# A change to a kernel

A Trainium2 kernel in Tile. Each change is traced through the code before it is run; then its result is given, and at the end why.

## The inputs

From the reference program:

~~~python
D_MODEL = 1024
BATCH = 1
SEQ = 4096
DEPTH = 1
CTX_LEN = 256
GRID_W = 64
D_HGRN = 512
HGRN_HEADS = 4
HGRN_HEAD_DIM = D_HGRN // HGRN_HEADS
HGRN_CHUNK = 64
D_CONV = 512
CONV_WIDTH = 31
D_MIX = D_HGRN + D_CONV
SPLITS = [D_HGRN, 2 * D_HGRN, 3 * D_HGRN, 4 * D_HGRN, 5 * D_HGRN,
          5 * D_HGRN + D_CONV, 5 * D_HGRN + 2 * D_CONV]
D_IN = 5 * D_HGRN + 3 * D_CONV
EPS = 1e-6
kernel_name = "hymba_hgrn2_conformer_dit_block"
_first_inputs = setup_inputs
_narrow_inputs = setup_inputs
_drawn_inputs = setup_inputs
def setup_inputs(seed: int = 0) -> dict:
    key = jax.random.key(seed)
    ks = jax.random.split(key, 20)
    nrm = jax.random.normal
    f32 = jnp.float32
    return {
        "x": nrm(ks[0], (BATCH, SEQ, D_MODEL), f32),
        "c": nrm(ks[1], (BATCH, D_MODEL), f32),
        "ctx": nrm(ks[2], (BATCH, CTX_LEN, D_MODEL), f32),
        "c_ctx": nrm(ks[3], (D_MODEL,), f32),
        "norm_g": 1.0 + 0.02 * nrm(ks[4], (DEPTH, D_MODEL), f32),
        "w_mod": 0.5 * D_MODEL ** -0.5 * nrm(ks[5], (DEPTH, D_MODEL, 3 * D_MODEL), f32),
        "b_mod": 0.02 * nrm(ks[6], (DEPTH, 3 * D_MODEL), f32),
        "w_in": D_MODEL ** -0.5 * nrm(ks[7], (DEPTH, D_MODEL, D_IN), f32),
        "lb_logits": 0.5 * nrm(ks[8], (DEPTH + 1, 2, D_HGRN), f32),
        "hgrn_norm_g": 1.0 + 0.02 * nrm(ks[9], (DEPTH, D_HGRN), f32),
        "conv_w": CONV_WIDTH ** -0.5 * nrm(ks[10], (DEPTH, CONV_WIDTH, D_CONV), f32),
        "conv_b": 0.02 * nrm(ks[11], (DEPTH, D_CONV), f32),
        "conv_ln_g": 1.0 + 0.02 * nrm(ks[12], (DEPTH, D_CONV), f32),
        "conv_ln_b": 0.02 * nrm(ks[13], (DEPTH, D_CONV), f32),
        "w_out": D_MIX ** -0.5 * nrm(ks[14], (DEPTH, D_MIX, D_MODEL), f32),
        "final_norm_g": 1.0 + 0.02 * nrm(ks[15], (D_MODEL,), f32),
    }
def setup_inputs(seed=0):
    import zlib
    import numpy as np
    out = dict(_first_inputs(seed))
    spreads = {}
    factors = {'ctx': 8.0,
     'c_ctx': 8.0,
     'norm_g': 8.0,
     'b_mod': 3.95,
     'hgrn_norm_g': 28.505,
     'conv_b': 24.531,
     'conv_ln_g': 40.192,
     'conv_ln_b': 39.072,
     'final_norm_g': 8.283}
    for name, (base, spread) in spreads.items():
        noise = np.random.default_rng([zlib.crc32(name.encode()), seed]).standard_normal(out[name].shape)
        drawn = base * np.exp(spread * noise) if base else spread * noise
        out[name] = __import__('jax').numpy.asarray(drawn.astype(out[name].dtype))
    for name, factor in factors.items():
        out[name] = (out[name] * factor).astype(out[name].dtype)
    return out
def setup_inputs(seed=0):
    out = dict(_narrow_inputs(seed))
    wider = {'hgrn_norm_g': 4.59, 'conv_ln_g': 4.67, 'conv_ln_b': 4.64, 'final_norm_g': 3.25}
    for name, times in wider.items():
        mean = out[name].mean()
        out[name] = (mean + times * (out[name] - mean)).astype(out[name].dtype)
    return out
def setup_inputs(seed=0):
    import zlib
    import numpy as np
    out = dict(_drawn_inputs(seed))
    spreads = {}
    factors = {}
    for name, (base, spread) in spreads.items():
        noise = np.random.default_rng([zlib.crc32(name.encode()), seed]).standard_normal(out[name].shape)
        drawn = base * np.exp(spread * noise) if base else spread * noise
        out[name] = __import__('jax').numpy.asarray(drawn.astype(out[name].dtype))
    for name, factor in factors.items():
        out[name] = (out[name] * factor).astype(out[name].dtype)
    return out
~~~

## The kernel

This version passes the check below. Parts that the changes do not touch are left out, as marked.

~~~python
from contextlib import ExitStack
import concourse.bass as bass
from concourse import mybir
from concourse._compat import with_exitstack
from concourse.masks import make_identity
F16 = mybir.dt.float16
BF16 = mybir.dt.bfloat16
F32 = mybir.dt.float32
F32R = mybir.dt.float32r
I32 = mybir.dt.int32
U8 = mybir.dt.uint8
AF = mybir.ActivationFunctionType
ALU = mybir.AluOpType
AX = mybir.AxisListType
PSUM = bass.MemoryType.PSUM
DRAM = bass.MemoryType.DRAM
P = 128
D = 1024
KC = D // P
T = 4096
TB = 256
NB = T // TB
CTX = 256
NH = 4
GW = 64
TAPS = 31
HALF = TAPS // 2
H = P // 2
EPS = 1e-6
LEVELS = (1, 2, 4, 8, 16, 32)
PASSES = ((0, 0), (1, 0), (0, 1))
G_Q, G_ZF, G_ZB, G_V, G_GA, G_U, G_UG, G_GB = range(8)
R_C, R_CC = 0, 8
R_NG, R_BM, R_LB, R_HG, R_CB, R_LG, R_LBI = 0, 8, 32, 48, 52, 56, 60
NROW = 64
def merge(*gens):
    runs = []
    for n, g in gens:
        runs.append([0, n, g])
    while runs:
        r = min(runs, key=lambda r: r[0] / r[1])
        try:
            next(r[2])
            r[0] += 1
        except StopIteration:
            runs.remove(r)
def chain(*gs):
    for g in gs:
        yield from g
def part(g, n):
    for _ in range(n):
        next(g)
        yield
def idle(n):
    for _ in range(n):
        yield
def rsqrt(nc, pool, out, v, n, tag, eng=None):
    eng = eng or nc.gpsimd
    y, t, h = out, pool.tile([P, n], F32, tag=tag + "t", name=tag + "t"), v
    nc.vector.tensor_scalar(y.bitcast(I32), v.bitcast(I32), -0.5, float(0x5F3759DF), ALU.mult, ALU.add)
    if n == 1:
        h = pool.tile([P, n], F32, tag=tag + "h", name=tag + "h")
        eng.tensor_scalar(h, v, -0.5, 0.0, ALU.mult, ALU.add)
    for _ in range(3):
        if n == 1:
            eng.tensor_scalar(t, y, y, h, ALU.mult, ALU.mult)
            eng.tensor_scalar(y, t, 1.5, y, ALU.add, ALU.mult)
        else:
            eng.tensor_tensor(t, y, y, ALU.mult)
            eng.tensor_tensor(t, t, v, ALU.mult)
            eng.tensor_scalar(t, t, -0.5, 1.5, ALU.mult, ALU.add)
            eng.tensor_tensor(y, y, t, ALU.mult)
def fap(t, off, dims):
    return bass.AP(t.tensor, t.offset + off, [list(t.ap[0])] + [list(d) for d in dims])
# ... lines 75 to 78 left out
):
    nc = tc.nc
    x, cx, out = x[0], cx[0], out[0]
    w_mod, w_in, w_out, conv_w = w_mod[0], w_in[0], w_out[0], conv_w[0]
    cp = ctx.enter_context(tc.tile_pool(name="cp", bufs=1))
    sm = ctx.enter_context(tc.tile_pool(name="sm", bufs=2))
    dr = ctx.enter_context(tc.tile_pool(name="dr", bufs=1, space=DRAM))
    ps_pr = ctx.enter_context(tc.tile_pool(name="ps_pr", bufs=2, space=PSUM))
    ps_tr = ctx.enter_context(tc.tile_pool(name="ps_tr", bufs=2, space=PSUM))
    ps_lv = ctx.enter_context(tc.tile_pool(name="ps_lv", bufs=2, space=PSUM))
    ps_o = ctx.enter_context(tc.tile_pool(name="ps_o", bufs=2, space=PSUM))
    def const(shape, dt=F32, name=None):
        return cp.tile(shape, dt, tag=name, name=name)
    ident = const([P, P], name="ident")
# ... lines 93 to 95 left out
    vec = const([P, NROW], name="vec")
# ... lines 97 to 101 left out
    gv = const([P, 2, KC], name="gv")
    shv = const([P, 2, KC], name="shv")
    ra = const([P, 2], name="ra")
    es = const([P, 2, 8], name="es")
    aTd = [dr.tile([P, 2, KC, TB], F16, tag=f"aTd{b}", name=f"aTd{b}") for b in range(NB)]
    opd = [dr.tile([P, NH * P], F32, tag=f"opd{g}", name=f"opd{g}") for g in range(T // P)]
    qbd = [dr.tile([P, NH * P], F32, tag=f"qbd{g}", name=f"qbd{g}") for g in range(T // P)]
    ubd = [dr.tile([P, NH * P], F32, tag=f"ubd{g}", name=f"ubd{g}") for g in range(T // P)]
    yrd = [dr.tile([P, 2, TB], F32, tag=f"yrd{b}", name=f"yrd{b}") for b in range(NB)]
    gud = [dr.tile([P, 2, TB], F32, tag=f"gud{b}", name=f"gud{b}") for b in range(NB)]
    gtd = dr.tile([P, D], F32, tag="gtd", name="gtd")
    w2d = {g: [dr.tile([P, 2, 2 * 512], F16, tag=f"w2d{g}_{i}", name=f"w2d{g}_{i}") for i in range(4)] for g in (G_GA, G_GB)}
    wod = [[dr.tile([P, KC, 512], F32, tag=f"wod{i}_{n}", name=f"wod{i}_{n}") for n in range(2)] for i in range(2)]
    def exponent(out_s, out_r, ssq):
        e = sm.tile([P, 2], F32, tag="expo", name="expo")[:, 0 : ssq.shape[1]]
        nc.vector.tensor_scalar(e, ssq, 2.0 ** -80, None, ALU.max)
        ei = e.bitcast(I32)
        nc.vector.tensor_scalar(ei, ei, 24, 23, ALU.logical_shift_right, ALU.logical_shift_left)
        nc.vector.tensor_scalar(out_r, e, 2.0 ** 64, None, ALU.mult)
        nc.vector.reciprocal(out_s, out_r)
        nc.vector.tensor_scalar(out_s, out_s, 2.0 ** 14, None, ALU.mult)
    sc2 = const([P, KC, 2], name="sc2")
    rwall = const([P, 8, 2], name="rwall")
    def group_scale(ssq, g):
        with tc.high_priority():
            tot = sm.tile([P, 1], F32, tag="tot", name="tot")
            nc.vector.tensor_reduce(tot, ssq, AX.X, ALU.add)
            pb = ps_lv.tile([P, 512], F32, tag="lv", name="pb")
            nc.tensor.matmul(pb[:, 0:1], ones, tot, start=True, stop=True)
            rw = rwall[:, g, :]
            tot2 = sm.tile([P, 1], F32, tag="tot2", name="tot2")
            nc.vector.tensor_copy(tot2, pb[:, 0:1])
            exponent(rw[:, 0:1], rw[:, 1:2], tot2)
    def evac_scale(g):
        for i in range(2):
            nc.vector.tensor_scalar(es[:, i, g : g + 1], rwall[:, g, 1:2], ra[:, i : i + 1], 2.0 ** -28, ALU.mult, ALU.mult)
    def split_chunk(hi, lo, st, g, dve=False):
        rw = rwall[:, g, 0:1]
        if dve:
            nc.vector.tensor_scalar(hi, st, rw, None, ALU.mult)
        else:
            nc.scalar.activation(hi, st, AF.Copy, scale=rw)
        nc.vector.scalar_tensor_tensor(lo, st, rw, hi, ALU.mult, ALU.subtract)
    def win_rows(g, k, n):
        return w_in[k * P : (k + n) * P, 512 * g : 512 * g + 512].rearrange("(k p) n -> p k n", p=P)
    wp = ctx.enter_context(tc.tile_pool(name="wp", bufs=1))
    e1 = ctx.enter_context(tc.tile_pool(name="e1", bufs=1))
    with ExitStack() as s1:
        W = {g: wp.tile([P, 2, KC, 512], F16, tag=f"w{g}", name=f"w{g}") for g in (G_ZF, G_V, G_U, G_UG)}
        pair = wp.tile([P, 2, 2, KC, 512], F16, tag="pair", name="pair")
        W[G_ZB], W[G_Q] = pair[:, 0], pair[:, 1]
        m1 = s1.enter_context(tc.tile_pool(name="m1", bufs=1))
        marks = {"sig": []}
        def after(ins):
            return tc.issue_after(ins.ins)
        def prep(src, r0, which, aT, spread=False):
            xt, ssq = [], sm.tile([P, 2], F32, tag="xssq", name="xssq")
            for i in range(2):
                t = e1.tile([P, D], F32, tag="xt", name="xt", bufs=3)
                nc.sync.dma_start(t, src[r0 + i * P : r0 + (i + 1) * P, :])
                xt.append(t)
            for i in range(2):
                junk = e1.tile([P, D], BF16, tag="junk", name="junk")
                nc.scalar.activation(junk, xt[i], AF.Square, accum_out=ssq[:, i : i + 1])
            yield
            r = sm.tile([P, 2], F32, tag="xr", name="xr")
            nc.vector.tensor_scalar(ssq, ssq, 1.0 / D, EPS, ALU.mult, ALU.add)
            rsqrt(nc, sm, r, ssq, 2, "xr")
            for i in range(2):
                nc.vector.tensor_scalar(xt[i], xt[i], r[:, i : i + 1], None, ALU.mult)
            yield
            for hf in range(2):
                if spread and hf:
                    A = e1.tile([P, 4, TB], F32, tag="f", name="A2", bufs=2)
                else:
                    A = e1.tile([P, 4, TB], F32, tag="A", name="A")
                for k2 in range(2):
                    if spread and hf:
                        ps = ps_o.tile([P, 2, TB], F32, tag="o", name="ps_x")
                    else:
                        ps = ps_tr.tile([P, 2, TB], F32, tag="tr", name="ps_x")
                    for kk in range(2):
                        k = hf * 4 + k2 * 2 + kk
                        for i in range(2):
                            nc.tensor.transpose(ps[:, kk, i * P : (i + 1) * P], xt[i][:, k * P : (k + 1) * P], ident)
                    for kk in range(2):
                        k = hf * 4 + k2 * 2 + kk
                        nc.scalar.activation(A[:, k2 * 2 + kk, :], ps[:, kk, :], AF.Identity,
                                             scale=gv[:, which, k : k + 1], bias=shv[:, which, k : k + 1])
                    yield
                sl = slice(hf * 4, hf * 4 + 4)
                nc.vector.tensor_copy(aT[:, 0, sl, :], A)
                marks["aT"] = nc.vector.tensor_tensor(aT[:, 1, sl, :], A, aT[:, 0, sl, :], ALU.subtract)
                yield
        N_PREP = 8
        def new_aT():
            return e1.tile([P, 2, KC, TB], F16, tag="aT", name="aT", bufs=2)
        def proj_cm(ps, w, aT, ct):
            for j in range(2):
                n = 0
                for wi, ai in PASSES:
                    for k in range(KC):
                        nc.tensor.matmul(ps[:, j, :], w[:, wi, k, (ct + j) * P : (ct + j + 1) * P], aT[:, ai, k, :],
                                         start=n == 0, stop=n == 23)
                        n += 1
                if j == 0:
                    yield
        def proj_v(which, aT, vt, i):
            pv = ps_pr.tile([P, 512], F32, tag="pr", name="pv")
            n = 0
            for wi, ai in PASSES:
                for k in range(KC):
                    nc.tensor.matmul(pv, aT[:, ai, k, i * P : (i + 1) * P], W[G_V][:, wi, k, :], start=n == 0, stop=n == 23)
                    n += 1
                    if n == 12:
                        yield
            nc.scalar.activation(vt, pv, AF.Copy, scale=es[:, which, G_V : G_V + 1])
            yield
        def proj_f(which, aT, fts):
            for d, g in ((0, G_ZF), (1, G_ZB)):
                for ct in (0, 2):
                    ps = ps_pr.tile([P, 2, TB], F32, tag="pr", name="ps_z")
# ... lines 224 to 235 left out
        masks = m1.tile([P, len(LEVELS), H], U8, name="masks")
        s_f = m1.tile([P, NH, P], F32, name="s_f")
        S = 512
        def raw(g):
            return W[g].rearrange("p a k n -> p (a k n)").bitcast(F32).rearrange("p (k n) -> p k n", n=512)
        def new_X():
            return m1.tile([P, 4, S], F32, tag="X", name="X", bufs=2)
        def small_tiles():
            res = []
            for pool, tag, n, bufs in ((m1, "km", 3, 3), (e1, "gu0", 1, 1), (e1, "gu1", 1, 1), (e1, "gu2", 1, 1), (m1, "SC", 2, 2)):
                for _ in range(n):
                    res.append(pool.tile([P, 1, 512], F32, tag=tag, name="raw", bufs=bufs))
            return res
        def load_w(g, parts, k=0):
            for t in parts:
                n = t.shape[1]
                nc.sync.dma_start(t, win_rows(g, k, n))
                k += n
        def halves(t, n=4):
            return [t[:, i : i + n, :] for i in range(0, t.shape[1], n)]
        def scale_w(g, parts):
            ssq = sm.tile([P, 8], F32, tag="ssq", name="ssq")
            k = 0
            for i, t in enumerate(parts):
                n = t.shape[1]
                nc.scalar.activation(W[g].bitcast(BF16)[:, 0, k : k + n, :], t, AF.Square, accum_out=ssq[:, i : i + 1])
                k += n
            group_scale(ssq[:, 0 : len(parts)], g)
        def split_w(g, parts):
            k = 0
            for t in parts:
                n = t.shape[1]
                split_chunk(W[g][:, 0, k : k + n, :], W[g][:, 1, k : k + n, :], t, g, dve=k % 4 == 2)
                k += n
                yield
        rows = m1.tile([NROW, P], F32, tag="sg", name="rows")
        cols = m1.tile([16, P], F32, tag="KT", name="cols")
        cwr = m1.tile([TAPS, 512], F32, tag="yr", name="cwr")
        for r0, src in ((R_C, c[0]), (R_CC, c_ctx)):
            nc.sync.dma_start(cols[r0 : r0 + 8, :], src.rearrange("(r p) -> r p", p=P))
        MOD = (2, 3, 0, 1)
        mod_st = {2: halves(raw(G_UG)), 3: halves(raw(G_U)), 0: halves(raw(G_Q)), 1: [new_X(), new_X()]}
        def load_mod(j, n):
            for i in range(0, KC, n):
                nc.sync.dma_start(mod_st[j][i // 4][:, i % 4 : i % 4 + n, :],
                                  w_mod[i * P : (i + n) * P, 512 * j : 512 * j + 512].rearrange("(k p) n -> p k n", p=P))
        load_mod(2, 4)
        for r0, src in ((R_NG, norm_g[0]), (R_BM, b_mod[0]), (R_LB, lb_logits.rearrange("a b n -> (a b n)")),
                        (R_HG, hgrn_norm_g[0]), (R_CB, conv_b[0]), (R_LG, conv_ln_g[0]), (R_LBI, conv_ln_b[0])):
# ... lines 285 to 296 left out
        pv1 = ps_lv.tile([P, 512], F32, tag="lv", name="pv1")
# ... lines 298 to 303 left out
        pv0 = ps_lv.tile([P, 512], F32, tag="lv", name="pv0")
# ... lines 305 to 310 left out
        pc0 = ps_lv.tile([P, 512], F32, tag="lv", name="pc0")
# ... lines 312 to 315 left out
        for j in MOD:
# ... lines 317 to 320 left out
            pm = ps_pr.tile([P, 512], F32, tag="pr", name="pm")
            for k in range(KC):
                nc.tensor.matmul(pm[0:2, :], sc2[:, k, :], mod_st[j][k // 4][:, k % 4, :], start=k == 0, stop=k == KC - 1)
            with tc.high_priority():
                mr = m1.tile([2, 512], F32, tag="ub", name="mr", bufs=2)
                nc.vector.tensor_copy(mr, pm[0:2, :])
                pt = ps_lv.tile([P, 512], F32, tag="lv", name="pt")
# ... lines 328 to 336 left out
        with tc.high_priority():
# ... lines 338 to 346 left out
            pb0 = ps_lv.tile([P, 512], F32, tag="lv", name="pb0")
# ... lines 348 to 359 left out
        evac_scale(G_ZB)
        with after(marks["aT"]):
            for _ in split_w(G_ZB, raws[G_ZB]):
                pass
        aT0 = new_aT()
        prep_x0 = prep(x, 0, 0, aT0)
        next(prep_x0)
        load_w(G_V, raws[G_V])
        it = e1.tile([P, H], I32, tag="q", name="it", bufs=2)
        ip = e1.tile([P, H], I32, tag="q", name="ip", bufs=2)
# ... lines 370 to 376 left out
        def later_weights():
            for g in (G_V, G_Q, G_UG, G_U):
                if g != G_V:
                    raws[g] = halves(new_X(), 2) + halves(new_X(), 2) if g == G_Q else small_tiles()
                    load_w(g, raws[g])
                i = {G_V: 0, G_Q: 1, G_UG: 2, G_U: 3}[g]
                if i:
                    with after(marks["sig"][i - 1]):
                        scale_w(g, raws[g])
                else:
                    scale_w(g, raws[g])
                evac_scale(g)
                yield from split_w(g, raws[g])
        N_LW = 4 + 4 + 8 + 8
        def new_f(gi):
            return e1.tile([P, 2, NH, P], F32, tag="f", name="f", bufs=2)
        def new_v():
            return m1.tile([P, NH, P], F32, tag="v", name="v", bufs=2)
        def double_f(ft, FL, h):
            n = S // (2 * h)
            if h == 1:
                a = fap(ft, 0, [[S, 2], [2, n]])
                b = fap(ft, 1, [[S, 2], [2, n]])
            else:
                a = fap(FL, flo(h), [[508, 2], [2, n]])
                b = fap(FL, flo(h) + 1, [[508, 2], [2, n]])
            nc.vector.tensor_tensor(fap(FL, flo(2 * h), [[508, 2], [1, n]]), a, b, ALU.mult)
        def flo(h):
            return {2: 0, 4: 256, 8: 384, 16: 448, 32: 480, 64: 496, 128: 504}[h]
        def half(ft, FL, h, b):
            n = S // (2 * h)
            if h == 1:
                return fap(ft, b, [[S, 2], [2, n]])
            return fap(FL, flo(h) + b, [[508, 2], [2, n], [0, h]])
        def xhalf(X, h, b, i0, step, cnt):
            n = S // (2 * h)
            dims = [[step, cnt], [2 * h, n]] + ([[1, h]] if h > 1 else [])
            return fap(X, i0 * S + b * h, dims)
        def keys_to_u(X, vt, d):
            pk = ps_tr.tile([P, NH, P], F32, tag="tr", name="pk")
            for hd in range(NH):
                nc.tensor.transpose(pk[:, hd, :], X[:, 3 * d, hd * P : (hd + 1) * P], ident)
            KT = m1.tile([P, NH, P], F32, tag="KT", name="KT", bufs=1)
            nc.scalar.copy(KT, pk)
            pu = ps_o.tile([P, NH, P], F32, tag="o", name="pu")
            for hd in range(NH):
                nc.tensor.matmul(pu[:, hd, :], KT[:, hd, :], vt[:, hd, :], start=True, stop=True)
            return pu
        def update(state, fcol, pu):
            for hd in range(NH):
                nc.vector.scalar_tensor_tensor(state[:, hd, :], state[:, hd, :], fcol[:, hd : hd + 1], pu[:, hd, :], ALU.mult, ALU.add)
        def new_FL():
            return m1.tile([P, 2, 508], F32, tag="FL", name="FL", bufs=2)
        def context(out_d):
            fc = [new_f(0), new_f(1)]
            yield from proj_f(1, aTc, fc)
            vc = []
            for i in range(2):
                v = new_v()
                yield from proj_v(1, aTc, v.rearrange("p a b -> p (a b)"), i)
                vc.append(v)
            out_d["c"] = (fc, vc)
        N_CTX = 14
        def context_states(fc, vc):
            Xs, FLs = [], []
            for gi in range(2):
                X = new_X()
                nc.vector.tensor_scalar(fap(X, 0, [[3 * S, 2], [1, S]]), fc[gi].rearrange("p d h t -> p d (h t)"), -1.0, 1.0, ALU.mult, ALU.add)
                Xs.append(X)
                FLs.append(new_FL())
            h = 1
            while h < P:
                for gi in range(2):
                    X, FL = Xs[gi], FLs[gi]
                    for d in range(2):
                        n = S // (2 * h)
                        xa = xhalf(X, h, d, 3 * d, S, 1)
                        if h == 1:
                            fa = fap(fc[gi], d * S + (1 - d), [[0, 1], [2, n]])
                        else:
                            fa = fap(FL, d * 508 + flo(h) + (1 - d), [[0, 1], [2, n], [0, h]])
                        nc.vector.tensor_tensor(xa, xa, fa, ALU.mult)
                    double_f(fc[gi], FL, h)
                yield
                h *= 2
            f0, f1 = FLs[0][:, :, 504:508], FLs[1][:, :, 504:508]
            nc.vector.tensor_copy(s_f, keys_to_u(Xs[0], vc[0], 0))
            yield
            nc.vector.tensor_copy(s_b, keys_to_u(Xs[1], vc[1], 1))
            yield
            update(s_f, f1[:, 0, :], keys_to_u(Xs[1], vc[1], 0))
            yield
            update(s_b, f0[:, 1, :], keys_to_u(Xs[0], vc[0], 1))
            yield
        N_CST = 11
        def project_fq(aT, d):
            d["f"] = [new_f(0), new_f(1)]
            yield from proj_f(0, aT, d["f"])
            d["q"] = [e1.tile([P, NH, P], F32, tag="q", name="q", bufs=2) for _ in range(2)]
            for ct in (0, 2):
                ps = ps_pr.tile([P, 2, TB], F32, tag="pr", name="ps_q")
                yield from proj_cm(ps, W[G_Q], aT, ct)
                for gi in range(2):
                    nc.scalar.activation(d["q"][gi][:, ct : ct + 2, :], ps[:, :, gi * P : (gi + 1) * P], AF.Copy, scale=es[:, 0, G_Q : G_Q + 1])
                yield
        N_FQ = 12
        def project_uv(b, aT, d):
            for ct in (0, 2):
                ps = ps_pr.tile([P, 2, TB], F32, tag="pr", name="ps_g")
                yield from proj_cm(ps, W[G_UG], aT, ct)
                sg = m1.tile([P, 2, TB], F32, tag="sg", name="sg")
                nc.scalar.activation(sg, ps, AF.Sigmoid, scale=es[:, 0, G_UG : G_UG + 1])
                yield
                pu = ps_pr.tile([P, 2, TB], F32, tag="pr", name="ps_u")
# ... lines 491 to 493 left out
                else:
                    gu = e1.tile([P, 2, TB], F32, tag=f"gu{(2 * b + ct // 2) % 3}", name="gu")
# ... lines 496 to 506 left out
        N_UV = 12
        def row_conv(b, d):
            gu = d["gu"]
            acc = late["yc"][:, b % 2, 0:2, :] if b == NB - 1 else m1.tile([P, 2, TB], F32, tag="yr", name="yr")
# ... lines 511 to 527 left out
        N_CONV = 2 * TAPS
        def hgrn(b, d):
            fts, Xs, FLs = d["f"], [new_X(), new_X()], [new_FL(), new_FL()]
            SD = m1.tile([P, 2, NH, H], F32, tag="SD", name="SD", bufs=1)
            def scores(keys, queries):
                pl = ps_lv.tile([P, 2, NH, H], F32, tag="lv", name="pl")
                for gi in range(2):
                    for hd in range(NH):
                        for t0 in (0, H):
                            nc.tensor.matmul(pl[t0 : t0 + H, gi, hd, :], keys[gi][:, hd, t0 : t0 + H], queries(gi, hd, t0), start=True, stop=True)
                return pl
            kaps = []
            for gi in range(2):
# ... lines 541 to 546 left out
                kap = m1.tile([P, NH, P], F32, tag="km", name="kap", bufs=3)
# ... lines 548 to 553 left out
            for li, h in enumerate(LEVELS):
                n = S // (2 * h)
                kms = []
                for gi in range(2):
                    km = m1.tile([P, NH, P], F32, tag="km", name="km", bufs=3)
# ... lines 559 to 574 left out
            pl = ps_lv.tile([P, 2, NH, H], F32, tag="lv", name="pl")
            for gi in range(2):
                for hd in range(NH):
                    lo, hi = slice(hd * P, hd * P + H), slice(hd * P + H, hd * P + P)
                    nc.tensor.matmul(pl[0:H, gi, hd, :], Xs[gi][:, 0, lo], Xs[gi][:, 2, hi], start=True, stop=True)
                    nc.tensor.matmul(pl[H:P, gi, hd, :], Xs[gi][:, 3, hi], Xs[gi][:, 1, lo], start=True, stop=True)
            SCs = []
            for gi in range(2):
                f, X, FL, g = fts[gi], Xs[gi], FLs[gi], 2 * b + gi
                SC = m1.tile([P, NH, P], F32, tag="SC", name="SC", bufs=2)
                for t0 in (0, H):
                    nc.scalar.copy(SC[t0 : t0 + H, :, t0 : t0 + H], SD[t0 : t0 + H, gi])
                    nc.scalar.copy(SC[t0 : t0 + H, :, H - t0 : P - t0], pl[t0 : t0 + H, gi])
                SCs.append(SC)
                xa, xb = xhalf(X, h, 0, 0, S, 2), xhalf(X, h, 1, 2, S, 2)
                nc.vector.tensor_tensor(xa, xa, half(f, FL, h, 1), ALU.mult)
                nc.vector.tensor_tensor(xb, xb, half(f, FL, h, 0), ALU.mult)
                double_f(f, FL, h)
                nc.sync.dma_start(qbd[g], X[:, 1, :])
                nc.vector.tensor_copy(fb_all[:, g, :], FL[:, 1, 504:508])
                yield
            for gi in range(2):
                X, FL, SC, v, g = Xs[gi], FLs[gi], SCs[gi], d["v"][gi], 2 * b + gi
                pu = keys_to_u(X, v, 0)
                yield
                po = ps_o.tile([P, NH, P], F32, tag="o", name="po")
# ... lines 601 to 604 left out
                osb = m1.tile([P, NH, P], F32, tag="ub", name="osb", bufs=2)
# ... lines 606 to 609 left out
                ub = m1.tile([P, NH, P], F32, tag="ub", name="ub", bufs=2)
# ... lines 611 to 613 left out
        N_HGRN = 22
        def gate_rows():
            acc = e1.tile([P, D], F32, tag="A", name="gacc")
            for k in range(KC):
                t = e1.tile([P, D], F32, tag="xt", name="wmt", bufs=3)
                nc.sync.dma_start(t, w_mod[k * P : (k + 1) * P, 2 * D : 3 * D])
                if k == 0:
                    nc.vector.tensor_scalar(acc, t, sc2[:, k, 0:1], None, ALU.mult)
                else:
                    nc.vector.scalar_tensor_tensor(acc, t, sc2[:, k, 0:1], acc, ALU.mult, ALU.add)
                yield
            bt = e1.tile([P, D], F32, tag="xt", name="bt", bufs=3)
            nc.sync.dma_start(bt, bass.AP(b_mod.tensor, b_mod.offset + 2 * D, [[0, P], [1, D]]))
            for j in range(2):
                sl = slice(512 * j, 512 * j + 512)
                pg = ps_o.tile([P, 512], F32, tag="o", name="pg")
                nc.tensor.matmul(pg, ones, acc[:, sl], start=True, stop=True)
                nc.vector.tensor_tensor(bt[:, sl], bt[:, sl], pg, ALU.add)
            nc.sync.dma_start(gtd, bt)
            yield
        def scale_w2(g):
            ssq = sm.tile([P, 8], F32, tag="ssq", name="ssq")
            for i in range(4):
                t = e1.tile([P, 2, 512], F32, tag="xt", name="wst", bufs=3)
                nc.sync.dma_start(t, win_rows(g, 2 * i, 2))
                yield
                yield
                junk = e1.tile([P, 2, 512], BF16, tag="junk", name="sqj")
                nc.scalar.activation(junk, t, AF.Square, accum_out=ssq[:, i : i + 1])
                yield
            group_scale(ssq[:, 0:4], g)
            evac_scale(g)
        def split_w2(g, i):
            t = e1.tile([P, 2 * 512], F32, tag="xt", name="wst", bufs=3)
            nc.sync.dma_start(t.rearrange("p (k n) -> p k n", n=512), win_rows(g, 2 * i, 2))
            yield
            hl = e1.tile([P, 2, 2 * 512], F16, tag="A", name="hl")
            split_chunk(hl[:, 0, :], hl[:, 1, :], t, g)
            nc.sync.dma_start(w2d[g][i], hl)
            yield
        def split_wo(k):
            gt = e1.tile([P, D], F32, tag="xt", name="gt", bufs=3)
            nc.sync.dma_start(gt, gtd)
            t = e1.tile([P, D], F32, tag="xt", name="wst", bufs=3)
            nc.sync.dma_start(t, w_out[k * P : (k + 1) * P, :])
            yield
            if k < 4:
                nc.vector.scalar_tensor_tensor(t, t, vec[:, R_HG + k : R_HG + k + 1], gt, ALU.mult, ALU.mult)
            else:
                nc.vector.tensor_tensor(t, t, gt, ALU.mult)
            hi = e1.tile([P, D], F32R, tag="xt", name="hi", bufs=3)
            lo = e1.tile([P, D], F32R, tag="A", name="lo")
            nc.scalar.copy(hi, t)
            nc.vector.tensor_tensor(lo, t, hi.bitcast(F32), ALU.subtract)
            for i, y in ((0, hi), (1, lo)):
                for n in range(2):
                    nc.sync.dma_start(wod[i][n][:, k, :], y[:, 512 * n : 512 * n + 512].bitcast(F32))
            yield
# ... lines 672 to 676 left out
        def load_w2():
            def gate_w(g, old):
                W2[g] = wp.tile([P, 2, KC, 512], F16, tag=f"w{old}", name=f"w2_{g}")
                for i in range(4):
                    nc.sync.dma_start(W2[g][:, :, 2 * i : 2 * i + 2, :].rearrange("p a k n -> p a (k n)"), w2d[g][i])
            def columns(b):
                nc.sync.dma_start(late["gu"][:, :, b * TB : (b + 1) * TB], gud[b])
            gate_w(G_GA, G_ZF)
            yield
            for b in range(NB - 2, NB - 6, -1):
                columns(b)
                yield
            gate_w(G_GB, G_UG)
            yield
            for b in range(NB - 6, -1, -1):
                columns(b)
            yield
            for n, old in ((0, G_U), (1, G_V)):
                W2[0, n] = wp.tile([P, KC, 512], F32R, tag=f"w{old}", name=f"wo0{n}")
                nc.gpsimd.dma_start(W2[0, n], wod[0][n])
                yield
        N_W2 = 9
        blk = [{} for _ in range(NB)]
        aTs = {0: aT0}
        cur = {}
        lw = later_weights()
        merge((N_CTX, context(cur)), (8, part(lw, 8)), (N_PREP, prep_x0))
        aTs[1] = new_aT()
        merge((N_CST, context_states(*cur["c"])), (N_FQ, project_fq(aTs[0], blk[0])), (N_LW - 8, lw), (N_PREP, prep(x, TB, 0, aTs[1])))
        for b in range(NB):
            d = blk[b]
            if b < NB - 1:
                nc.sync.dma_start(aTd[b], aTs[b])
            else:
                late["gu"] = wp.tile([P, 2, T], F32, tag="pair", name="gu_all")
                late["yc"] = e1.tile([P, 2, 4, TB], F32, tag="aT", name="ycs", bufs=2)
# ... lines 713 to 721 left out
            if b in side:
                gens.append((26, chain(*side[b])))
            if b + 2 < NB:
                aTs[b + 2] = new_aT()
                gens.append((2 * N_PREP, chain(idle(N_PREP), prep(x, (b + 2) * TB, 0, aTs[b + 2]))))
            if b == NB - 1:
                gens.append((N_W2, load_w2()))
            merge(*gens)
    with ExitStack() as s2:
        Wa, Wb = W2[G_GA], W2[G_GB]
        gu_all, ycs = late["gu"], late["yc"]
        m2 = s2.enter_context(tc.tile_pool(name="m2", bufs=1, reuse_waits="tile"))
        ops = e1.tile([P, 2, NH, P], F32, tag="xt", name="ops", bufs=3)
        def load_block(b, d):
            d["aT"] = new_aT()
            nc.sync.dma_start(d["aT"], aTd[b])
        def gates(b, d):
            aT = d["aT"]
            d["ga"] = e1.tile([P, 2, 512], F32, tag="f", name="ga", bufs=2)
            for i in (1, 0):
                ps = ps_pr.tile([P, 512], F32, tag="pr", name="ps_ga")
# ... lines 743 to 751 left out
            for ct in (0, 2):
                ps = ps_pr.tile([P, 2, TB], F32, tag="pr", name="ps_gb")
# ... lines 754 to 762 left out
                if b % 2:
                    gb = e1.tile([P, 2, TB], F32, tag="q", name="gb", bufs=2)
                else:
                    gb = e1.tile([P, 2, TB], F32, tag=f"gu{2 - ct // 2}", name="gb")
                nc.scalar.activation(gb, ps, AF.Silu, scale=es[:, 0, G_GB : G_GB + 1])
                d["gb"].append(gb)
        N_GATE = 14
# ... lines 770 to 791 left out
        N_COL = 2 * TAPS - 1
        def load_group2(g, d):
            op = ops[:, g % 2]
            nc.sync.dma_start(op.rearrange("p h t -> p (h t)"), opd[g])
            qb = m2.tile([P, NH, P], F32, tag="qb", name="qb", bufs=1)
            nc.sync.dma_start(qb.rearrange("p h t -> p (h t)"), qbd[g])
            ub = m2.tile([P, NH, P], F32, tag="ub", name="ub", bufs=1)
            nc.sync.dma_start(ub.rearrange("p h t -> p (h t)"), ubd[g])
            d[g] = (op, ub, qb)
        def group_in(g, d):
            gi = g % 2
            op, ub, qb = d[g]
            yc = d["yc"]
            tk = slice(gi * P, (gi + 1) * P)
            xt = e1.tile([P, D], F32, tag="xt", name="xt", bufs=3)
            nc.sync.dma_start(xt, x[g * P : (g + 1) * P, :])
            pi = ps_lv.tile([P, NH, P], F32, tag="lv", name="pi")
            for hd in range(NH):
# ... lines 810 to 814 left out
            ps = ps_tr.tile([P, 512], F32, tag="tr", name="ps_c")
            for j in range(4):
                nc.tensor.transpose(ps[:, j * P : (j + 1) * P], yc[:, j, tk], ident)
            bs = sm.tile([P, 6], F32, tag="bs", name="bs")
            ba = sm.tile([P, 2], F32, tag="ba", name="ba")
# ... lines 820 to 822 left out
            r = sm.tile([P, 1], F32, tag="lnr", name="lnr")
            rsqrt(nc, sm, r, ba[:, 1:2], 1, "lnr")
            nm = sm.tile([P, 1], F32, tag="lnm", name="lnm")
            nc.gpsimd.tensor_tensor(nm, ba[:, 0:1], r, ALU.mult)
            nc.gpsimd.tensor_scalar(nm, nm, -1.0, 0.0, ALU.mult, ALU.add)
            yn = e1.tile([P, NH, P], F32, tag="gu0", name="yn")
            nc.scalar.activation(yn.rearrange("p h t -> p (h t)"), ps, AF.Identity, scale=r, bias=nm)
            yield
            sq = sm.tile([P, NH], F32, tag="osq", name="osq")
            junk = e1.tile([P, 512], BF16, tag="junk", name="jk")
            for hd in range(NH):
                nc.scalar.activation(junk[:, 0:P], op[:, hd, :], AF.Square, accum_out=sq[:, hd : hd + 1])
            nc.vector.tensor_scalar(sq, sq, 1.0 / P, EPS, ALU.mult, ALU.add)
            ro = sm.tile([P, NH], F32, tag="or", name="or")
            rsqrt(nc, sm, ro, sq, NH, "or")
            yield
            ps = ps_tr.tile([P, NH, P], F32, tag="tr", name="ps_d")
# ... lines 840 to 851 left out
            yh = m2.tile([P, 2, NH, P], F32R, tag="yh", name="yh", bufs=2)
            yl = m2.tile([P, 2, NH, P], F32R, tag="yl", name="yl", bufs=2)
# ... lines 854 to 856 left out
            ps = ps_tr.tile([P, NH, P], F32, tag="tr", name="ps_o")
# ... lines 858 to 863 left out
        N_IN = 7
        def group_out(g, d):
            yh, yl, h = d["y", g]
            hs = sm.tile([P, 2], F32, tag="hs", name="hs")
            for nh in range(2):
                sl = slice(nh * 512, nh * 512 + 512)
                py = ps_o.tile([P, 512], F32, tag="o", name="py")
                n = 0
                for y, wi in ((yh, 0), (yh, 1), (yl, 0)):
                    for k in range(KC):
                        nc.tensor.matmul(py, y[:, k // 4, k % 4, :], W2[wi, nh][:, k, :], start=n == 0, stop=n == 23)
                        n += 1
                        if n % 6 == 0:
                            yield
                nc.vector.tensor_tensor(h[:, sl], py, h[:, sl], ALU.add)
                junk = e1.tile([P, 512], BF16, tag="junk", name="jk")
                nc.scalar.activation(junk, h[:, sl], AF.Square, accum_out=hs[:, nh : nh + 1])
            r = sm.tile([P, 1], F32, tag="hr", name="hr")
            hv = sm.tile([P, 1], F32, tag="hv", name="hv")
# ... lines 883 to 887 left out
        N_OUT = 8
        NG = T // P
# ... lines 890 to 892 left out
        fng = e1.tile([P, D], F32, tag="A", name="fng")
# ... lines 894 to 896 left out
        for n in range(2):
            W2[1, n] = m2.tile([P, KC, 512], F32R, tag=f"wo1{n}", name=f"wo1{n}")
# ... lines 899 to 919 left out
_INS = ["x", "c", "ctx", "c_ctx", "norm_g", "w_mod", "b_mod", "w_in", "lb_logits", "hgrn_norm_g",
        "conv_w", "conv_b", "conv_ln_g", "conv_ln_b", "w_out", "final_norm_g"]
_OUTS = [((1, T, D), "float32")]
def kernel(**inputs):
# ... lines 924 to 930 left out
    for name in _INS:
        a = _np.ascontiguousarray(inputs[name])
        arrays[f"in_{name}_dram"] = a
        args.append(nc.dram_tensor(f"in_{name}_dram", a.shape, _mybir.dt.from_np(a.dtype), kind="ExternalInput").ap())
    for i, (shape, dtype) in enumerate(_OUTS):
        dt = _mybir.dt.from_np(_np.dtype(dtype))
        args.append(nc.dram_tensor(f"out_{i}_dram", shape, dt, kind="ExternalOutput").ap())
# ... lines 938 to 943 left out
~~~

## The check

Each version is built for the chip and then run in the instruction-level simulator with its race detector on. The run must end, and the outputs must be finite and agree with the reference within bounds. A version can fail by a data race, a semaphore race, a deadlock, NaN or inf, wrong values, a read of memory that it has not written, or a refusal by the build. The simulator fills memory that was never written with NaN and refuses most reads of bytes that still belong to an earlier tile. Tile gives a tile its slot at its first write; tiles of one tag take their slots in the order in which the code first writes them, while other ready work may be reordered; a deadlock over slots is found when the kernel is built. The race detector takes semaphore waits and drains, with what follows from them, as order. Queue order serves between TensorE's matmuls and transposes, except in the row-tile case below; on another engine it does not order a compute instruction's write after an earlier compute instruction's read, whatever the distance. It also counts as data races, when nothing orders them, two engines on one PSUM bank and 32-partition quadrant, reads included; two matmuls from different row tiles of one tiling mode into one bank and quadrant; and two Pool instructions in which different Q7 cores both read or both write the same 16 partitions, the cores being counted from each operand's start partition. A wait on an engine's compute instruction covers its earlier compute instructions. Most reads of SBUF or PSUM bytes last written under another tensor's name are refused, padding included.

## Change 1, to the kernel above

~~~diff
--- before.py
+++ after.py
@@ -110,6 +110,7 @@
     yrd = [dr.tile([P, 2, TB], F32, tag=f"yrd{b}", name=f"yrd{b}") for b in range(NB)]
     gud = [dr.tile([P, 2, TB], F32, tag=f"gud{b}", name=f"gud{b}") for b in range(NB)]
     gtd = dr.tile([P, D], F32, tag="gtd", name="gtd")
+    gsd = dr.tile([2, D], F32, tag="gsd", name="gsd")
     w2d = {g: [dr.tile([P, 2, 2 * 512], F16, tag=f"w2d{g}_{i}", name=f"w2d{g}_{i}") for i in range(4)] for g in (G_GA, G_GB)}
     wod = [[dr.tile([P, KC, 512], F32, tag=f"wod{i}_{n}", name=f"wod{i}_{n}") for n in range(2)] for i in range(2)]
     def exponent(out_s, out_r, ssq):
@@ -157,11 +158,11 @@
         def prep(src, r0, which, aT, spread=False):
             xt, ssq = [], sm.tile([P, 2], F32, tag="xssq", name="xssq")
             for i in range(2):
-                t = e1.tile([P, D], F32, tag="xt", name="xt", bufs=3)
+                t = e1.tile([P, D], F32, tag="xt", name="xt", bufs=2)
                 nc.sync.dma_start(t, src[r0 + i * P : r0 + (i + 1) * P, :])
                 xt.append(t)
             for i in range(2):
-                junk = e1.tile([P, D], BF16, tag="junk", name="junk")
+                junk = e1.tile([P, D], BF16, tag="A", name="junk")
                 nc.scalar.activation(junk, xt[i], AF.Square, accum_out=ssq[:, i : i + 1])
             yield
             r = sm.tile([P, 2], F32, tag="xr", name="xr")
@@ -194,6 +195,27 @@
                 marks["aT"] = nc.vector.tensor_tensor(aT[:, 1, sl, :], A, aT[:, 0, sl, :], ALU.subtract)
                 yield
         N_PREP = 8
+        def prep_rows(r0, aT):
+            for i in range(2):
+                t = e1.tile([P, D], F32, tag="xt", name="xt", bufs=2)
+                hl = e1.tile([P, 2, D], F16, tag="A", name="hl")
+                nc.sync.dma_start(t, x[r0 + i * P : r0 + (i + 1) * P, :])
+                yield
+                ssq = sm.tile([P, 1], F32, tag="xssq", name="xssq")
+                nc.scalar.activation(hl[:, 0, :].bitcast(BF16), t, AF.Square, accum_out=ssq)
+                nc.vector.tensor_scalar(ssq, ssq, 1.0 / D, EPS, ALU.mult, ALU.add)
+                r = sm.tile([P, 1], F32, tag="xr", name="xr")
+                rsqrt(nc, sm, r, ssq, 1, "xq")
+                yield
+                nc.vector.scalar_tensor_tensor(t, t, r, gs[:, 0, :], ALU.mult, ALU.mult)
+                nc.vector.tensor_tensor(t, t, gs[:, 1, :], ALU.add)
+                yield
+                nc.scalar.copy(hl[:, 0, :], t)
+                nc.vector.tensor_tensor(hl[:, 1, :], t, hl[:, 0, :], ALU.subtract)
+                for j in range(2):
+                    nc.sync.dma_start_transpose(aT[:, j, :, i * P : (i + 1) * P], hl[:, j, :])
+                yield
+        N_ROWS = 8
         def new_aT():
             return e1.tile([P, 2, KC, TB], F16, tag="aT", name="aT", bufs=2)
         def proj_cm(ps, w, aT, ct):
@@ -242,7 +264,7 @@
             return m1.tile([P, 4, S], F32, tag="X", name="X", bufs=2)
         def small_tiles():
             res = []
-            for pool, tag, n, bufs in ((m1, "km", 3, 3), (e1, "gu0", 1, 1), (e1, "gu1", 1, 1), (e1, "gu2", 1, 1), (m1, "SC", 2, 2)):
+            for pool, tag, n, bufs in ((m1, "km", 3, 3), (e1, "gu0", 1, 1), (e1, "gu1", 1, 1), (e1, "gu2", 1, 1), (m1, "SC", 1, 1), (m1, "SD", 1, 1)):
                 for _ in range(n):
                     res.append(pool.tile([P, 1, 512], F32, tag=tag, name="raw", bufs=bufs))
             return res
@@ -361,6 +383,14 @@
         with after(marks["aT"]):
             for _ in split_w(G_ZB, raws[G_ZB]):
                 pass
+        gs = m1.tile([P, 2, D], F32, name="gs")
+        pgs = ps_lv.tile([P, 512], F32, tag="lv", name="pgs")
+        gsr = m1.tile([KC, 2, P], F32, tag="KT", name="gsr")
+        for i, t in enumerate((gv, shv)):
+            nc.tensor.transpose(pgs[0:KC, i * P : (i + 1) * P], t[:, 0, :], ident)
+        nc.vector.tensor_copy(gsr.rearrange("k a p -> k (a p)"), pgs[0:KC, 0 : 2 * P])
+        nc.sync.dma_start(gsd.rearrange("a (k p) -> k a p", p=P), gsr)
+        nc.sync.dma_start(gs, bass.AP(gsd.tensor, gsd.offset, [[0, P], [D, 2], [1, D]]))
         aT0 = new_aT()
         prep_x0 = prep(x, 0, 0, aT0)
         next(prep_x0)
@@ -578,14 +608,8 @@
                     lo, hi = slice(hd * P, hd * P + H), slice(hd * P + H, hd * P + P)
                     nc.tensor.matmul(pl[0:H, gi, hd, :], Xs[gi][:, 0, lo], Xs[gi][:, 2, hi], start=True, stop=True)
                     nc.tensor.matmul(pl[H:P, gi, hd, :], Xs[gi][:, 3, hi], Xs[gi][:, 1, lo], start=True, stop=True)
-            SCs = []
             for gi in range(2):
                 f, X, FL, g = fts[gi], Xs[gi], FLs[gi], 2 * b + gi
-                SC = m1.tile([P, NH, P], F32, tag="SC", name="SC", bufs=2)
-                for t0 in (0, H):
-                    nc.scalar.copy(SC[t0 : t0 + H, :, t0 : t0 + H], SD[t0 : t0 + H, gi])
-                    nc.scalar.copy(SC[t0 : t0 + H, :, H - t0 : P - t0], pl[t0 : t0 + H, gi])
-                SCs.append(SC)
                 xa, xb = xhalf(X, h, 0, 0, S, 2), xhalf(X, h, 1, 2, S, 2)
                 nc.vector.tensor_tensor(xa, xa, half(f, FL, h, 1), ALU.mult)
                 nc.vector.tensor_tensor(xb, xb, half(f, FL, h, 0), ALU.mult)
@@ -594,7 +618,11 @@
                 nc.vector.tensor_copy(fb_all[:, g, :], FL[:, 1, 504:508])
                 yield
             for gi in range(2):
-                X, FL, SC, v, g = Xs[gi], FLs[gi], SCs[gi], d["v"][gi], 2 * b + gi
+                X, FL, v, g = Xs[gi], FLs[gi], d["v"][gi], 2 * b + gi
+                SC = m1.tile([P, NH, P], F32, tag="SC", name="SC", bufs=1)
+                for t0 in (0, H):
+                    nc.scalar.copy(SC[t0 : t0 + H, :, t0 : t0 + H], SD[t0 : t0 + H, gi])
+                    nc.scalar.copy(SC[t0 : t0 + H, :, H - t0 : P - t0], pl[t0 : t0 + H, gi])
                 pu = keys_to_u(X, v, 0)
                 yield
                 po = ps_o.tile([P, NH, P], F32, tag="o", name="po")
@@ -615,14 +643,14 @@
         def gate_rows():
             acc = e1.tile([P, D], F32, tag="A", name="gacc")
             for k in range(KC):
-                t = e1.tile([P, D], F32, tag="xt", name="wmt", bufs=3)
+                t = e1.tile([P, D], F32, tag="xt", name="wmt", bufs=2)
                 nc.sync.dma_start(t, w_mod[k * P : (k + 1) * P, 2 * D : 3 * D])
                 if k == 0:
                     nc.vector.tensor_scalar(acc, t, sc2[:, k, 0:1], None, ALU.mult)
                 else:
                     nc.vector.scalar_tensor_tensor(acc, t, sc2[:, k, 0:1], acc, ALU.mult, ALU.add)
                 yield
-            bt = e1.tile([P, D], F32, tag="xt", name="bt", bufs=3)
+            bt = e1.tile([P, D], F32, tag="xt", name="bt", bufs=2)
             nc.sync.dma_start(bt, bass.AP(b_mod.tensor, b_mod.offset + 2 * D, [[0, P], [1, D]]))
             for j in range(2):
                 sl = slice(512 * j, 512 * j + 512)
@@ -634,41 +662,41 @@
         def scale_w2(g):
             ssq = sm.tile([P, 8], F32, tag="ssq", name="ssq")
             for i in range(4):
-                t = e1.tile([P, 2, 512], F32, tag="xt", name="wst", bufs=3)
+                t = e1.tile([P, 2, 512], F32, tag="xt", name="wst", bufs=2)
+                junk = e1.tile([P, 2, 512], BF16, tag="A", name="sqj")
                 nc.sync.dma_start(t, win_rows(g, 2 * i, 2))
                 yield
                 yield
-                junk = e1.tile([P, 2, 512], BF16, tag="junk", name="sqj")
                 nc.scalar.activation(junk, t, AF.Square, accum_out=ssq[:, i : i + 1])
                 yield
             group_scale(ssq[:, 0:4], g)
             evac_scale(g)
         def split_w2(g, i):
-            t = e1.tile([P, 2 * 512], F32, tag="xt", name="wst", bufs=3)
+            t = e1.tile([P, 2 * 512], F32, tag="xt", name="wst", bufs=2)
+            hl = e1.tile([P, 2, 2 * 512], F16, tag="A", name="hl")
             nc.sync.dma_start(t.rearrange("p (k n) -> p k n", n=512), win_rows(g, 2 * i, 2))
             yield
-            hl = e1.tile([P, 2, 2 * 512], F16, tag="A", name="hl")
             split_chunk(hl[:, 0, :], hl[:, 1, :], t, g)
             nc.sync.dma_start(w2d[g][i], hl)
             yield
         def split_wo(k):
-            gt = e1.tile([P, D], F32, tag="xt", name="gt", bufs=3)
-            nc.sync.dma_start(gt, gtd)
-            t = e1.tile([P, D], F32, tag="xt", name="wst", bufs=3)
-            nc.sync.dma_start(t, w_out[k * P : (k + 1) * P, :])
-            yield
-            if k < 4:
-                nc.vector.scalar_tensor_tensor(t, t, vec[:, R_HG + k : R_HG + k + 1], gt, ALU.mult, ALU.mult)
-            else:
-                nc.vector.tensor_tensor(t, t, gt, ALU.mult)
-            hi = e1.tile([P, D], F32R, tag="xt", name="hi", bufs=3)
-            lo = e1.tile([P, D], F32R, tag="A", name="lo")
-            nc.scalar.copy(hi, t)
-            nc.vector.tensor_tensor(lo, t, hi.bitcast(F32), ALU.subtract)
-            for i, y in ((0, hi), (1, lo)):
-                for n in range(2):
-                    nc.sync.dma_start(wod[i][n][:, k, :], y[:, 512 * n : 512 * n + 512].bitcast(F32))
-            yield
+            for n in range(2):
+                sl = slice(512 * n, 512 * n + 512)
+                gw = e1.tile([P, 2, 512], F32, tag="xt", name="gw", bufs=2)
+                hl = e1.tile([P, 2, 512], F32R, tag="A", name="hl")
+                nc.sync.dma_start(gw[:, 0, :], gtd[:, sl])
+                nc.sync.dma_start(gw[:, 1, :], w_out[k * P : (k + 1) * P, sl])
+                yield
+                w = gw[:, 1, :]
+                if k < 4:
+                    nc.vector.scalar_tensor_tensor(w, w, vec[:, R_HG + k : R_HG + k + 1], gw[:, 0, :], ALU.mult, ALU.mult)
+                else:
+                    nc.vector.tensor_tensor(w, w, gw[:, 0, :], ALU.mult)
+                nc.scalar.copy(hl[:, 0, :], w)
+                nc.vector.tensor_tensor(hl[:, 1, :], w, hl[:, 0, :].bitcast(F32), ALU.subtract)
+                for i in range(2):
+                    nc.sync.dma_start(wod[i][n][:, k, :], hl[:, i, :].bitcast(F32))
+                yield
         side = {1: [gate_rows()], 2: [scale_w2(G_GA), scale_w2(G_GB)]}
         for i in range(4):
             side[3 + i] = [split_w2(G_GA, i), split_w2(G_GB, i)]
@@ -702,7 +730,7 @@
         lw = later_weights()
         merge((N_CTX, context(cur)), (8, part(lw, 8)), (N_PREP, prep_x0))
         aTs[1] = new_aT()
-        merge((N_CST, context_states(*cur["c"])), (N_FQ, project_fq(aTs[0], blk[0])), (N_LW - 8, lw), (N_PREP, prep(x, TB, 0, aTs[1])))
+        merge((N_CST, context_states(*cur["c"])), (N_FQ, project_fq(aTs[0], blk[0])), (N_LW - 8, lw), (N_ROWS, prep_rows(TB, aTs[1])))
         for b in range(NB):
             d = blk[b]
             if b < NB - 1:
@@ -723,7 +751,7 @@
                 gens.append((26, chain(*side[b])))
             if b + 2 < NB:
                 aTs[b + 2] = new_aT()
-                gens.append((2 * N_PREP, chain(idle(N_PREP), prep(x, (b + 2) * TB, 0, aTs[b + 2]))))
+                gens.append((2 * N_ROWS, chain(idle(N_ROWS), prep_rows((b + 2) * TB, aTs[b + 2]))))
             if b == NB - 1:
                 gens.append((N_W2, load_w2()))
             merge(*gens)
@@ -731,7 +759,7 @@
         Wa, Wb = W2[G_GA], W2[G_GB]
         gu_all, ycs = late["gu"], late["yc"]
         m2 = s2.enter_context(tc.tile_pool(name="m2", bufs=1, reuse_waits="tile"))
-        ops = e1.tile([P, 2, NH, P], F32, tag="xt", name="ops", bufs=3)
+        ops = m2.tile([P, 2, NH, P], F32, name="ops")
         def load_block(b, d):
             d["aT"] = new_aT()
             nc.sync.dma_start(d["aT"], aTd[b])
@@ -803,7 +831,7 @@
             op, ub, qb = d[g]
             yc = d["yc"]
             tk = slice(gi * P, (gi + 1) * P)
-            xt = e1.tile([P, D], F32, tag="xt", name="xt", bufs=3)
+            xt = e1.tile([P, D], F32, tag="xt", name="xt", bufs=2)
             nc.sync.dma_start(xt, x[g * P : (g + 1) * P, :])
             pi = ps_lv.tile([P, NH, P], F32, tag="lv", name="pi")
             for hd in range(NH):
@@ -829,7 +857,7 @@
             nc.scalar.activation(yn.rearrange("p h t -> p (h t)"), ps, AF.Identity, scale=r, bias=nm)
             yield
             sq = sm.tile([P, NH], F32, tag="osq", name="osq")
-            junk = e1.tile([P, 512], BF16, tag="junk", name="jk")
+            junk = m2.tile([P, 512], BF16, tag="junk", name="jk")
             for hd in range(NH):
                 nc.scalar.activation(junk[:, 0:P], op[:, hd, :], AF.Square, accum_out=sq[:, hd : hd + 1])
             nc.vector.tensor_scalar(sq, sq, 1.0 / P, EPS, ALU.mult, ALU.add)
@@ -876,7 +904,7 @@
                         if n % 6 == 0:
                             yield
                 nc.vector.tensor_tensor(h[:, sl], py, h[:, sl], ALU.add)
-                junk = e1.tile([P, 512], BF16, tag="junk", name="jk")
+                junk = m2.tile([P, 512], BF16, tag="junk", name="jk")
                 nc.scalar.activation(junk, h[:, sl], AF.Square, accum_out=hs[:, nh : nh + 1])
             r = sm.tile([P, 1], F32, tag="hr", name="hr")
             hv = sm.tile([P, 1], F32, tag="hv", name="hv")
~~~

### Trace

1. The hunks in order.
 - `gsd`: a new DRAM tile [2, 1024].
 - `prep`: `xt` goes from 3 to 2 slots, and `junk` moves to tag `A`.
 - `prep_rows`: new. It uses `xt`, `A`, `xssq`, `xr`, `xqt`, `xqh`, `gs`, and two DMA transposes per row group into `aT`.
 - `small_tiles`: SC 2 becomes SC 1 plus SD 1.
 - Set-up: `gs` (m1, 8 KiB), `pgs` (PSUM `lv`), `gsr` (tag `KT`), and a trip through `gsd`.
 - `hgrn`: SC has one slot and is filled inside the second gi loop.
 - `gate_rows`, `scale_w2`, `split_w2`, `split_wo`: two `xt` slots, junk and hi/lo in `A`.
 - The two merges call `prep_rows`.
 - Stage 2: `ops` and `junk` move to m2.

2. Values of `gs`. `gv[:, 0, k]` holds channel k*128+p. The transpose of [128, 8] gives [8, 128] in `pgs[0:8, i*128:(i+1)*128]`, columns 0..255 of one bank. The copy fills all of `gsr` [8, 2, 128]. The write `"a (k p) -> k a p"` puts (k, a, p) at a*1024 + k*128 + p, so row a is in channel order. The read uses steps [0,128],[1024,2],[1,1024], giving [P, 2, D] with every byte written. Is the DRAM read ordered after the write? Both go through the tensor of `gsd`, whose accesses Tile tracks, and the AP built by hand keeps `gsd.tensor`, as `fap` keeps its tile's tensor. Two DMAs on one queue are not ordered by the queue, by the Trainium skill's DMA page, so the order comes from Tile's semaphore on that tracked dependency.

3. Arithmetic of `prep_rows`. Old: x*r, transpose, times gv plus shv. New: `(t * r) * gs[:,0]` then `+ gs[:,1]`, in row layout; the same value up to rounding. `hl[:,0]` is its F16 rounding and `hl[:,1]` the residual. `rsqrt` with n = 1 creates `h` and takes y*y*h with h = -v/2, then (t+1.5)*y: the Newton step, already used in this form by `group_in`. `ssq` [P,1] is written by `accum_out` before it is read. The square's output lands in `hl[:,0]` seen as BF16, 2 bytes as F16; the later copy overwrites it before any read.

4. DMA transpose. Source `hl[:, j, :]` is [128 tokens, 1024]; destination `aT[:, j, :, i*128:(i+1)*128]` is [128, 8, 128]. The needed mapping is out[p, k, t] = in[t, k*128+p], which matches the blocks of 128 columns. The DMA page asks for SP or ACT as issuer, a 2-byte dtype, an SBUF destination, partitions in multiples of 16 and 32-byte alignment. F16 is 2 bytes; 128 partitions; offsets are multiples of 256 bytes. The same page warns that two transposing streams corrupt each other; all these are on `nc.sync`, one stream, and the gpsimd DMA in `load_w2` does not transpose. Whether the builder takes a three-dimensional destination is the remaining doubt; nothing printed contradicts it. For i = 0 and 1, j = 0 and 1 the four destinations cover the whole `aT`.

5. Deadlock between `xt` (2) and `A` (1), block 1. `gate_rows` holds `acc` in `A` while it takes eight `wmt` tiles and `bt`. If `prep_rows` took both `xt` slots while its `hl` waited for `A`, the next `wmt` would wait for ever. Does the merge permit that? `gate_rows` has 9 yields at weight 26, so its last resumption has key 9/26 = 0.35. `prep_rows` has 8 idle steps at weight 16, so its first DMA comes at key 0.5. Thus all of `gate_rows` is written first, and its tiles come first in both tags. Closed by `chain(idle(N_ROWS), ...)`.

6. Block 2. `scale_w2` twice has 24 yields, reaching key 24/26, so it overlaps `prep_rows`. The side holds one `xt`, whose only further need is `A` for one activation; `prep_rows` holds one `xt` and then `hl`. Example: `hl` is live and the side's `sqj` waits. `hl` is freed by a copy, a subtract and two DMAs that need no `xt` and no `A`, so it ends. Next the side's `t` needs a slot and follows its previous tile's last reader. If `sqj` came before `hl`, it ends after its own activation. `prep_rows` at i = 1 asks for `xt` only after the i = 0 steps are written. No cycle. Moving `tile()` of `sqj` earlier changes nothing, since the slot comes at the first write.

7. Blocks 3 to 6: `split_w2` twice gives 4 yields, ending at 4/26, before 0.5. `split_wo` now has 4 yields per k; the side lines are left out, but each call holds one `xt` and one `A` at a time and waits for nothing taken later, so any interleave is like step 6. Its values: n = 0 and 1 write columns 512n..512n+511 of high and low into `wod[0][n]` and `wod[1][n]`, as before.

8. Early prep. `junk` in `A` comes before `A` of hf = 0; each is released after its own last access. `prep_x0` holds both `xt` slots through the first merge, where `context` uses `f` and `v`, and `part(lw, 8)` uses weight tiles. `prep_rows(TB)` then follows in code order.

9. `small_tiles`: 3+1+1+1+1+1 = 8 tiles of [P,1,512], still covering KC = 8. SD is 2*4*64*4 = 2048 bytes, the same size. The second call's tiles wait for the first's splits, which come earlier in the code.

10. `hgrn`. `pl` and SD now live until gi = 1 copies them. `lv` has 2 banks; `group_scale` in block 2 needs one and leaves `pl` alone. SC of gi = 1 waits for the matmuls that read SC of gi = 0 (partly left out), which need `po` and `pu` in `ps_o`, not a second SC. The four copies per gi still fill all four quadrants of SC. The matmuls into `pl` precede every read. The new `X` products do not touch SD or `pl`; the matmuls reading `X` are issued before them and tracked.

11. Space. Per partition in stage 1: -4096 (`xt`) -2048 (`junk`) -2048 (SC) +8192 (`gs`) = 0. `xqt` and `xqh` add 2 tags * 2 slots * 32 = 128 bytes; `gsr` fits in `KT`. Stage 2: e1 loses 6144, m2 gains 4096 + 1024. The full total cannot be formed from the printed lines, and 128 bytes is small.

12. Stage 2. `ops` held one of three `xt` slots before, leaving two; now `xt` has two and `ops` its own 4 KiB. `junk` in m2 is written before anything reads it, and both uses share shape and dtype. `gs` is in m1 and its last reader is in stage 1.

13. Weighing. No fault followed from the printed lines. The riskiest new access is the DMA transpose into `aT`, closed by its 2-byte dtype, its issue from `nc.sync` alone and Tile's tracking of `hl` and `aT`; the slot cycle of step 5 is closed by the idle steps. What remains is builder acceptance and 128 bytes of space. The forecast is a pass.

Verdict before the run: it passes the check (chance of passing: 77 in 100).

### Result

The version passed the check.

## Why change 1 passed

A near version deadlocked:

~~~text
DeadlockException: Deadlock detected!
Tile gu_all_16964 (needed by I-17513, InstDMACopy from kernel.py::717) is waiting for a slot of tag 'pair' of pool 'wp' (bufs=1); all of that tag's slots are held by pair_262.
Tile xt_4132 (needed by I-4133, InstDMACopy from kernel.py::202) is waiting for a slot of tag 'xt' (without tag= or offset=, a tile's tag is its name) of pool 'e1' (bufs=2); all of that tag's slots are held by wst_4093, xt_4130.
Tile km_4805 (needed by I-4806, InstTensorCopy from kernel.py::595) is waiting for a slot of tag 'km' (without tag= or offset=, a tile's tag is its name) of pool 'm1' (bufs=3); all of that tag's slots are held by kap_4694, kap_4756, km_4803.
[cut]
~~~

From that version to this one (the hunks that bear on the fault; 4 others are left out):

~~~diff
--- before.py
+++ after.py
@@ -197,28 +197,24 @@
         N_PREP = 8
         def prep_rows(r0, aT):
-            xt, ssq = [], sm.tile([P, 2], F32, tag="xssq", name="xssq")
             for i in range(2):
                 t = e1.tile([P, D], F32, tag="xt", name="xt", bufs=2)
+                hl = e1.tile([P, 2, D], F16, tag="A", name="hl")
                 nc.sync.dma_start(t, x[r0 + i * P : r0 + (i + 1) * P, :])
-                xt.append(t)
-            for i in range(2):
-                junk = e1.tile([P, D], BF16, tag="A", name="junk")
-                nc.scalar.activation(junk, xt[i], AF.Square, accum_out=ssq[:, i : i + 1])
-            yield
-            r = sm.tile([P, 2], F32, tag="xr", name="xr")
-            nc.vector.tensor_scalar(ssq, ssq, 1.0 / D, EPS, ALU.mult, ALU.add)
-            rsqrt(nc, sm, r, ssq, 2, "xr")
-            yield
-            for i in range(2):
-                nc.vector.scalar_tensor_tensor(xt[i], xt[i], r[:, i : i + 1], gs[:, 0, :], ALU.mult, ALU.mult)
-                nc.vector.tensor_tensor(xt[i], xt[i], gs[:, 1, :], ALU.add)
-                yield
-                hl = e1.tile([P, 2, D], F16, tag="A", name="hl")
-                nc.scalar.copy(hl[:, 0, :], xt[i])
-                nc.vector.tensor_tensor(hl[:, 1, :], xt[i], hl[:, 0, :], ALU.subtract)
+                yield
+                ssq = sm.tile([P, 1], F32, tag="xssq", name="xssq")
+                nc.scalar.activation(hl[:, 0, :].bitcast(BF16), t, AF.Square, accum_out=ssq)
+                nc.vector.tensor_scalar(ssq, ssq, 1.0 / D, EPS, ALU.mult, ALU.add)
+                r = sm.tile([P, 1], F32, tag="xr", name="xr")
+                rsqrt(nc, sm, r, ssq, 1, "xq")
+                yield
+                nc.vector.scalar_tensor_tensor(t, t, r, gs[:, 0, :], ALU.mult, ALU.mult)
+                nc.vector.tensor_tensor(t, t, gs[:, 1, :], ALU.add)
+                yield
+                nc.scalar.copy(hl[:, 0, :], t)
+                nc.vector.tensor_tensor(hl[:, 1, :], t, hl[:, 0, :], ALU.subtract)
                 for j in range(2):
                     nc.sync.dma_start_transpose(aT[:, j, :, i * P : (i + 1) * P], hl[:, j, :])
                 yield
-        N_ROWS = 6
+        N_ROWS = 8
         def new_aT():
             return e1.tile([P, 2, KC, TB], F16, tag="aT", name="aT", bufs=2)
~~~

The easiest place to break is the pair of tags `xt` (two slots) and `A` (one slot), shared by `prep_rows` and `scale_w2` in block 2. In the passing code each generator holds at most one `xt` tile. `prep_rows` writes the second group's `t` only after the first group's `nc.vector.tensor_tensor(hl[:, 1, :], t, hl[:, 0, :], ALU.subtract)`, the last reader of its `t`. A side `wst` needs only one `A` tile and no further `xt`. Two holders fit two slots.

The near version loaded both row tiles first. The message shows `xt_4132` waiting while `wst_4093` and `xt_4130` hold both slots. `xt_4130` could not be freed: its scaling needs `r`, computed from both columns of `ssq`, hence from `xt_4132`. `wst_4093` likely waited for its `sqj` in `A`, written in the code after the second `junk` of `prep_rows`, which needs `xt_4132` too. That closes the cycle. The waits of `km_4805` and `gu_all_16964` are likely consequences. The rule is from the code and the check: slots come at the first write, in code order within a tag. So moving the `tile()` lines of `sqj` and `hl` cannot cure it; the one-group loop does. The `A` link and the block are inferred.

On a chip. No chip run of this version is shown, and a pass in the simulator leaves that open.

The trace in hindsight. The forecast was right. Step 6 decided it: `prep_rows` "at i = 1 asks for `xt` only after the i = 0 steps are written", and the side holds one `xt`. It also rightly called the earlier `tile()` of `sqj` inert. Recounted: 9/26 is 0.35 against 8/16, 24 yields for two `scale_w2`, 8 raw tiles, -4096 - 2048 - 2048 + 8192 = 0, and 128 bytes for `xqt` and `xqh`. Step 13 ranked the transpose as riskiest, though the near run broke on the slots. The pass settles the builder's acceptance of the three-dimensional transpose destination and the space. Step 7 rested partly on left-out `side` lines, step 10 on the left-out SC readers, and step 11 had no full total.

To carry over. When a change cuts a shared tag's slots, count how many tiles of it each interleaved generator holds at once, and check that none needs, before freeing its first, a second one that the others can hold back, or a turn in another tag behind a tile that itself waits for a slot of the shared tag. Judge by the first writes, not by where `tile()` stands.
